# A change to a kernel

A Trainium2 kernel in raw Bass. Each change is traced through the code before it is run; then its result is given, and at the end why.

## The inputs

From the reference program:

~~~python
D_MODEL = 1024
BATCH = 1
SEQ = 256
DEPTH = 2
N_NSA_HEADS = 8
N_NSA_KV = 2
NSA_GROUP = N_NSA_HEADS // N_NSA_KV
N_SB_HEADS = 4
N_FOX_HEADS = 4
HEAD_DIM = D_MODEL // (N_NSA_HEADS + N_SB_HEADS + N_FOX_HEADS)
MIX_WIDTH = (N_NSA_HEADS + N_SB_HEADS + N_FOX_HEADS) * HEAD_DIM
ROPE_DIM = HEAD_DIM // 4
ROPE_THETA = 500000.0
CMP_BLOCK = 32
CMP_STRIDE = 16
CMP_HIDDEN = HEAD_DIM
SEL_BLOCK = 64
SEL_TOPK = 16
WINDOW = 512
Q_BLOCK = 128
SEL_Q_BLOCK = 32
MEM_LEN = 256
N_MEM_HEADS = 4
MEM_HEAD_DIM = 64
D_FF = 2816
CONV_WIDTH = 3
EPS = 1e-6
NSA_Q = N_NSA_HEADS * HEAD_DIM
NSA_KV = N_NSA_KV * HEAD_DIM
NSA_GATES = 3 * N_NSA_HEADS
SB_W = N_SB_HEADS * HEAD_DIM
FOX_W = N_FOX_HEADS * HEAD_DIM
IN_COLS = NSA_Q + 6 * NSA_KV + NSA_GATES + 3 * SB_W + 3 * FOX_W + N_FOX_HEADS
GRID_W = 64
CTX_LEN = 256
N_MIXERS = 2
RET_HEADS = 4
RET_QK_DIM = D_MODEL // RET_HEADS
RET_V_DIM = 2 * D_MODEL // RET_HEADS
RET_CHUNK = 128
DECAY_EXP_FWD = 5.0
DECAY_EXP_BWD = 5.5
def setup_inputs(seed=0):
    out = dict(first_inputs(seed))
    for name, value in second_inputs(seed + 1).items():
        if name != "x":
            out[name + "_2"] = value
    return out
def setup_inputs(seed=0):
    import zlib
    import numpy as np
    out = dict(_drawn_inputs(seed))
    spreads = {}
    factors = {'norm_mix': 3.144,
     'b_forget': 3.522,
     'cmp_pe_k': 8.0,
     'norm_cross': 8.0,
     'norm_mem': 8.0,
     'conv_b': 4.748,
     'norm_mix_2': 3.9,
     'norm_ffn_2': 6.535,
     'final_norm_2': 2.715}
    for name, (base, spread) in spreads.items():
        noise = np.random.default_rng([zlib.crc32(name.encode()), seed]).standard_normal(out[name].shape)
        drawn = base * np.exp(spread * noise) if base else spread * noise
        out[name] = __import__('jax').numpy.asarray(drawn.astype(out[name].dtype))
    for name, factor in factors.items():
        out[name] = (out[name] * factor).astype(out[name].dtype)
    return out
~~~

## The kernel

This version passes the check below. Parts that the changes do not touch are left out, as marked.

~~~python
import numpy as np
from contextlib import ExitStack
import concourse.bass as bass
from concourse import mybir
S = 256
D = 1024
KB = D // 128
DEPTH = 2
DH = 64
D_FF = 2816
FB = D_FF // 128
NC_BLK = 16
# ... lines 13 to 56 left out
V_CW = _take(DEPTH * 2 * FB * 3)
# ... lines 58 to 131 left out
class Chain:
    def __init__(self, eng, sem):
        self.eng, self.sem, self.n, self.i, self.per = eng, sem, 0, None, 0
    def value(self):
        return self.n if self.i is None else self.i * self.per + self.n
    def link(self, ins):
        ins.then_inc(self.sem, 1)
        self.n += 1
        self.eng.wait_ge(self.sem, self.value())
# ... lines 141 to 145 left out
def transformer(nc, xT_d, memT_d, ctxT_d, cond_d, stream_d, vecs_d, const_d, rope1_d, rope2_d, decay_d,
                gw_d, w1_d, w2_d, out_d):
# ... lines 148 to 150 left out
    with ctx:
        def sb(name, shape, dt=F32):
            return ctx.enter_context(nc.sbuf_tensor(name, shape, dt))
        def sem(name):
            return ctx.enter_context(nc.semaphore(name))
# ... lines 156 to 162 left out
        scr2 = sb("scr2", [128, 4, S])
        rms = sb("rms", [128, S])
        rstd = sb("rstd", [128, S])
        rstd_m = sb("rstd_m", [128, S])
# ... lines 167 to 172 stand in the diff
        gw = sb("gw", [128, KB, 28])
        gwh = sb("gwh", [128, KB, 28], F32R)
        gwl = sb("gwl", [128, KB, 28], F32R)
        gates = sb("gates", [128, 2, 24])
# ... lines 177 to 181 left out
        w2 = sb("w2", [64, 2, DH])
# ... lines 183 to 228 left out
        acc = [ctx.enter_context(nc.psum_tensor(f"acc{i}", [128, 512], F32)) for i in range(4)]
        proj = [ctx.enter_context(nc.psum_tensor(f"proj{i}", [128, 512], F32)) for i in range(2)]
        ob = [ctx.enter_context(nc.psum_tensor(f"ob{i}", [128, 512], F32)) for i in range(2)]
        misc = ob[1]
# ... lines 233 to 236 left out
        in_x, in_x2, in_mem, in_vec, in_ones, in_const, in_ctx = (
            sem(n) for n in ("in_x", "in_x2", "in_mem", "in_vec", "in_ones", "in_const", "in_ctx"))
        in_rope1, in_rope2, in_gw, in_w1v, in_w1k, in_w2 = (
            sem(n) for n in ("in_rope1", "in_rope2", "in_gw", "in_w1v", "in_w1k", "in_w2"))
        in_decay = [sem("in_decay0"), sem("in_decay1")]
        arrived = [sem(f"arrived{r}") for r in range(RING)]
        loaded = sem("loaded")
        consumed = sem("consumed")
        wh_ready = sem("wh_ready")
        mm_done = sem("mm_done")
        bank_free = [sem("bank_free0"), sem("bank_free1")]
        sq_ready, sq_used, rms_ready = sem("sq_ready"), sem("sq_used"), sem("rms_ready")
        t_ready, nh_ready, nl_ready = sem("t_ready"), sem("nh_ready"), sem("nl_ready")
        x_ready = sem("x_ready")
        a_chain, v_chain, p_chain = sem("a_chain"), sem("v_chain"), sem("p_chain")
        setup_a, setup_v, setup_p = sem("setup_a"), sem("setup_v"), sem("setup_p")
        gwh_ready, gwl_ready, gate_mm, gates_ready, fa_ready, fl_ready, fw_ready, cc_mm, cc_ready = (
            sem(n) for n in ("gwh_ready", "gwl_ready", "gate_mm", "gates_ready", "fa_ready", "fl_ready", "fw_ready", "cc_mm", "cc_ready"))
        rope_mm, cos_done, rope_done = sem("rope_mm"), sem("cos_done"), sem("rope_done")
        turn_mm, turned = sem("turn_mm"), sem("turned")
        kb_ready, part_mm, part_ready, hid_mm, hid_ready, cmp_mm, kc_ready, vc_ready, zero_ready = (
            sem(n) for n in ("kb_ready", "part_mm", "part_ready", "hid_mm", "hid_ready", "cmp_mm", "kc_ready", "vc_ready", "zero_ready"))
        cs_mm, cs_ready, ce_ready, pc_ready, pct_mm, pct_ready = (
            sem(n) for n in ("cs_mm", "cs_ready", "ce_ready", "pc_ready", "pct_mm", "pct_ready"))
        sc_ready, max_ready, exp_ready, p_ready, t_mm, pt_ready, pv_done = (
            sem(n) for n in ("sc_ready", "max_ready", "exp_ready", "p_ready", "t_mm", "pt_ready", "pv_done"))
        ln_ready, sp_ready, cut_ready = (sem(n) for n in ("ln_ready", "sp_ready", "cut_ready"))
        oh_ready, ol_ready = sem("oh_ready"), sem("ol_ready")
        tap_ready, silu_ready, prod_ready, fh_ready, fl2_ready = (
            sem(n) for n in ("tap_ready", "silu_ready", "prod_ready", "fh_ready", "fl2_ready"))
        in_cond, mod_ready, ret_sc, ret_w, ret_o, ret_sq, ret_ms, ret_rms, ret_t, ret_h, ret_l = (
# ... lines 268 to 273 stand in the diff
            for j in range(4):
                for g in range(2):
                    for branch in (1, 2):
                        out.append(dict(kind="soft", b=j, g=g, q=P[64 * g:64 * g + 64, j, :],
                                        k=P[64 * g:64 * g + 64, 8 + branch, :], v=2 * (branch - 1),
# ... lines 279 to 285 left out
        def units_memory():
            return finish([dict(kind="full", b=h // 2, g=h % 2, q=mq[64 * (h % 2):64 * (h % 2) + 64, h // 2, :],
                                k=mk[64 * (h % 2):64 * (h % 2) + 64, h // 2, :], v=2 * (h // 2), gate=None, first=True)
                           for h in range(4)])
        def finish(units):
            for n, u in enumerate(units):
                u["ends"] = n + 1 == len(units) or units[n + 1]["b"] != u["b"]
                u["starts"] = n == 0 or units[n - 1]["b"] != u["b"]
            return units
        def count(units, kinds):
            return sum(u["kind"] in kinds for u in units)
# ... lines 297 to 302 left out
        def loop(eng, steps, step, chain=None, per=0, peel=False):
# ... lines 304 to 314 left out
        def _(sp):
# ... lines 316 to 350 left out
        def _(act):
# ... lines 352 to 354 left out
            def split(r, s):
                act.wait_ge(loaded, r + 1)
                A(WH[:, s, :], ring[:, r % RING, :], ACT.Copy).then_inc(wh_ready, 1)
            def weights(k, evac=None, per=0, peel=False, before=None, tail=None, after=None):
                st = TABLE[k]
                def step(i, last):
                    for s in range(2):
# ... lines 362 to 364 left out
                        if before:
                            before(i, s)
# ... lines 367 to 380 left out
            def upper(step, count):
                act.wait_ge(prod_ready, count)
                A(FH[:, step, :], prod[:], ACT.Copy).then_inc(fh_ready, 1)
            def copy_to(dst, scale=1.0):
                def evac(i, s):
                    A(dst(i * 2 + s), proj[s][:, 0:S], ACT.Copy, scale=scale).then_inc(bank_free[s], 1)
# ... lines 387 to 423 left out
            def x_is(count):
                act.wait_ge(x_ready, count)
            def attend(units):
                u0, U = n["u"], len(units)
                def exps(v):
                    u, un = u0 + v, units[v]
                    if un["kind"] == "stick":
                        act.wait_ge(sc_ready, u + 1)
                        act.wait_ge(t_mm, u - 1)
                        p = scr1[:, 2 * (u % 2):2 * (u % 2) + 2, :].rearrange("p a n -> p (a n)")[:, 0:384]
                        chain.link(A(p, acc[u % 2][:, 0:384], ACT.Abs))
                        chain.link(A(p, p, ACT.Exp, scale=-1.0))
                        A(p, p, ACT.Ln, bias=1.0).then_inc(ln_ready, 1)
                        n["stick"] += 1
                        return
                    act.wait_ge(max_ready, n["soft"] + 1)
                    if u >= 2:
                        act.wait_ge(t_mm, u - 1)
                    for qt, (c, w) in enumerate(((0, 256), (256, 256)) if un["kind"] == "full" else ((0, 128), (128, 256))):
                        ins = A(scr1[:, 2 * (u % 2):2 * (u % 2) + 2, :].rearrange("p a n -> p (a n)")[:, c:c + w],
                                acc[u % 2][:, c:c + w], ACT.Exp, bias=nmax[:, u % 2, qt:qt + 1],
                                accum_out=sums[:, u % 2, qt:qt + 1])
                    ins.then_inc(exp_ready, 1)
                    n["soft"] += 1
                def turned_copy(v):
                    u, un = u0 + v, units[v]
                    act.wait_ge(t_mm, u + 1)
                    if u >= 2:
                        act.wait_ge(pv_done, u - 1)
                    w = 512 if un["kind"] == "full" else 384
                    dst = scr2[:, 2 * (u % 2):2 * (u % 2) + 2, :].rearrange("p a n -> p (a n)")[:, 0:w]
                    if un["kind"] == "stick":
                        A(dst, acc[u % 2][:, 0:w], ACT.Exp).then_inc(pt_ready, 1)
                    else:
                        A(dst, acc[2 + u % 2][:, 0:w], ACT.Copy).then_inc(pt_ready, 1)
                def out_block(v):
                    act.wait_ge(pv_done, u0 + v + 1)
                    A(AH[:, units[v]["b"], 0, :], ob[n["o"] % 2][:, 0:S], ACT.Copy).then_inc(oh_ready, 1)
                    n["o"] += 1
                exps(0)
                for v in range(U):
                    if v + 1 < U:
                        exps(v + 1)
                    turned_copy(v)
                    if v and units[v - 1]["ends"]:
                        out_block(v - 1)
                out_block(U - 1)
                n["u"] += U
# ... lines 472 to 477 stand in the diff
                        square(x, 0, kb)
                    act.wait_ge(in_x2, 16)
# ... lines 480 to 498 stand in the diff
                    A(mqkb[:], const[:, C_MQK:C_MQK + 128], ACT.Copy)
                    A(mkqb[:], const[:, C_MKQ:C_MKQ + 128], ACT.Copy)
                def memory_squares(step):
                    if step == 0:
                        act.wait_ge(in_mem, 16)
# ... lines 504 to 509 stand in the diff
                        for kb in (2 * step - 4, 2 * step - 3):
                            high(n["split"], kb, sel=1)
                weights(k0, copy_to(lambda j: P[:, j, :], DH ** -0.5), after=memory_squares if i == 0 else None)
                weights(k0 + 1, copy_to(lambda j: P[:, 8 + j, :]), after=memory_high)
                n["split"] += 1
                def mem_kv(step, s):
                    A((mk if step == 0 else mq)[:, s, :], proj[s][:, 0:S], ACT.Copy).then_inc(bank_free[s], 1)
# ... lines 517 to 526 left out
                for t, (dst, bank) in enumerate(((Vt[:, 0:4, :], proj[0]), (Vt[:, 4:8, :], proj[1]), (Vt[:, 8:12, :], ob[0]),
                                                 (Vm[:], acc[0]))):
                    act.wait_ge(turn_mm, 4 * i + t + 1)
                    A(dst, bank[:].rearrange("p (a n) -> p a n", a=4), ACT.Copy).then_inc(turned, 1)
# ... lines 531 to 536 left out
                A(CC[:], misc[:, 0:S], ACT.Copy).then_inc(cc_ready, 1)
# ... lines 538 to 543 left out
                A(csum[:, 0, :], proj[0][:, 0:DH], ACT.Copy).then_inc(part_ready, 1)
                act.wait_ge(part_mm, 2 * i + 2)
                A(csum[:, 1, :], proj[1][:, 0:DH], ACT.Copy).then_inc(part_ready, 1)
                act.wait_ge(hid_mm, 2 * i + 1)
                A(hidv[:], acc[0][0:64, 0:2 * NC_BLK].rearrange("p (g n) -> p g n", g=2).unsqueeze(2).to_broadcast([64, 2, 8, NC_BLK]),
                  ACT.Silu).then_inc(hid_ready, 1)
                act.wait_ge(hid_mm, 2 * i + 2)
                A(hidk[:], acc[1][0:64, 0:2 * NC_BLK].rearrange("p (g n) -> p g n", g=2), ACT.Silu).then_inc(hid_ready, 1)
                act.preload_act_table_set("natural_log_exp_and_others")
                act.wait_ge(cmp_mm, 2 * i + 2)
                A(kcmp[:], misc[:, 0:NC_BLK], ACT.Copy).then_inc(kc_ready, 1)
# ... lines 555 to 557 left out
                A(PcT[:], proj[1][:, 0:S], ACT.Copy).then_inc(pct_ready, 1)
                attend(units_first())
# ... lines 560 to 563 left out
                attend(units_memory())
# ... lines 565 to 567 left out
                def up(step, s):
# ... lines 569 to 572 left out
                    w2 = vecs[:, bass.ds(V_CW + i * 2 * FB * 3 + 2 * 2 * FB + j, 1)]
# ... lines 574 to 576 left out
                    A(cv[:, s, :], proj[s][:, 0:S], ACT.Identity, bias=cb, scale=w2).then_inc(tap_ready, 1)
# ... lines 578 to 584 left out
                weights(k0 + 6, up_upper, peel=True, before=up)
# ... lines 586 to 590 left out
            def second_ffn(k, layer, first):
                norm(x, shift=mod_of(layer, 3), squared=True)
                q = n["q"] + 1
                def swiglu(step, s):
                    if s == 0:
                        A(cv[:, 0, :], proj[0][:, 0:S], ACT.Silu).then_inc(bank_free[0], 1)
                    else:
                        act.wait_ge(bank_free[1], step + (q + 1))
                        A(FH[:, step, :], prod[:], ACT.Copy).then_inc(fh_ready, 1)
# ... lines 600 to 613 left out
            def gate(i, s):
                A(G2[:, i * 2 + s, :], proj[s][:, 0:S], ACT.Silu).then_inc(bank_free[s], 1)
            act.preload_act_table(ACT.Silu)
            weights(K + 1, gate)
            def keys(i, s):
                A(K2[:, i * 2 + s, :], proj[s][:], ACT.Copy, scale=256 ** -0.5).then_inc(bank_free[s], 1)
            weights(K + 2, keys)
            def values(i, s):
                act.wait_ge(turn_mm, i * 2 + (4 * DEPTH + s - 1))
                A(scr1[:, 2 * s:2 * s + 2, :].rearrange("p a n -> p (a n)"), proj[s][:], ACT.Copy).then_inc(bank_free[s], 1)
# ... lines 624 to 626 left out
            for h in range(RET_HEADS):
# ... lines 628 to 631 left out
                o = ob if h % 2 == 0 else proj
# ... lines 633 to 636 left out
                A(rms[:], acc[2][:, 0:S], ACT.Sqrt, bias=eps, scale=1.0 / 512).then_inc(ret_rms, 1)
                act.wait_ge(ret_t, h + 1)
                A(AH[:, 2 * h:2 * h + 2, :, :].rearrange("p a b n -> p (a b) n"), G2[:, 4 * h:4 * h + 4, :], ACT.Copy).then_inc(ret_h, 1)
# ... lines 640 to 645 left out
            def conv_in(i, s):
                if s == 0:
                    act.wait_ge(bank_free[1], i + (q + 1))
                    A(cv[:, 0, :], proj[0][:, 0:S], ACT.Copy).then_inc(bank_free[0], 1)
# ... lines 650 to 652 left out
            def conv_gate(i, s):
                A(cv[:, s, :], CU[:, i * 2 + s, 1:S + 1], ACT.Copy,
                  scale=vecs[:, bass.ds(i * 2 + (V_CW2 + KB + s), 1)]).then_inc(tap_ready, 1)
            def conv_upper(i, s):
                act.wait_ge(bank_free[s], i + (q2 + 2))
                A(FH[:, i * 2 + s, :], prod[:], ACT.Copy).then_inc(fh_ready, 1)
            weights(K + 8, conv_upper, before=conv_gate)
# ... lines 660 to 664 left out
        def _(dve):
            V = nc.vector
            chain = Chain(dve, v_chain)
            n = dict(norm=0, split=0, q=0, u=0, soft=0, stick=0, o=0, tap=0, pair=0, gated=0, x=0, bank=0)
            def split(r, p, s):
                dve.wait_ge(wh_ready, p + 1)
                V.tensor_tensor(WL[:, s, :], ring[:, r % RING, :], WH[:, s, :].bitcast(F32), ALU.subtract).then_inc(consumed, 1)
# ... lines 672 to 680 left out
            def residual(gate):
                for b in range(4):
                    n["bank"] += 1
                    dve.wait_ge(bank_done, n["bank"])
                    if gate is None:
                        V.tensor_tensor(x[:, 2 * b:2 * b + 2, :], x[:, 2 * b:2 * b + 2, :],
                                        acc[b][:].rearrange("p (a n) -> p a n", a=2), ALU.add).then_inc(x_ready, 1)
                        n["x"] += 1
                        continue
                    for kb in (2 * b, 2 * b + 1):
                        V.scalar_tensor_tensor(out=x[:, kb, :], in0=acc[b][:, kb % 2 * S:kb % 2 * S + S], scalar=gate[:, kb:kb + 1],
# ... lines 692 to 694 left out
            def weights(k, evac=None, per=0, peel=False, before=None, gate=None, into_x=False, after=None):
                st = TABLE[k]
                def part(i, last):
# ... lines 698 to 702 left out
                    for s in range(2):
                        if last and s == 1 and into_x:
                            residual(gate)
                        if before:
                            dve.wait_ge(mm_done, i * 2 + (st["p0"] + s + 1))
                            before(i, s)
# ... lines 709 to 712 left out
                        if evac:
                            if not before:
# ... lines 715 to 739 left out
            def lower(step, count):
                dve.wait_ge(fh_ready, count)
                V.tensor_tensor(FL[:, step, :], prod[:], FH[:, step, :].bitcast(F32), ALU.subtract).then_inc(fl2_ready, 1)
# ... lines 743 to 751 left out
            def low(m, kb, sel=0, shift=None):
                dve.wait_ge(nh_ready, 8 * m + kb + 1)
                hi = AH[:, kb, sel, :].bitcast(F32)
                if shift is None:
                    V.tensor_tensor(AL[:, kb, sel, :], scr2[:, kb % 4, :], hi, ALU.subtract).then_inc(nl_ready, 1)
                else:
                    V.scalar_tensor_tensor(out=AL[:, kb, sel, :], in0=scr2[:, kb % 4, :], scalar=shift[:, kb:kb + 1],
                                           in1=hi, op0=ALU.add, op1=ALU.subtract).then_inc(nl_ready, 1)
# ... lines 760 to 774 left out
            def attend(units):
                u0, U = n["u"], len(units)
# ... lines 777 to 779 left out
                def first(v):
                    u, un = u0 + v, units[v]
# ... lines 782 to 784 left out
                    for qt, (c, w) in enumerate(((0, 256), (256, 256)) if un["kind"] == "full" else ((0, 128), (128, 256))):
                        ins = V.tensor_reduce(nmax[:, u % 2, qt:qt + 1], acc[u % 2][:, c:c + w], AX.X, ALU.max, negate=True)
                    ins.then_inc(max_ready, 1)
                def second(v):
                    u, un = u0 + v, units[v]
                    if un["kind"] == "stick":
                        dve.wait_ge(ln_ready, n["stick"] + 1)
                        V.scalar_tensor_tensor(out=prob(u)[:, 0:384], in0=acc[u % 2][:, 0:384], scalar=0.0, in1=prob(u)[:, 0:384],
# ... lines 793 to 806 left out
                def out_block(v):
                    dve.wait_ge(oh_ready, n["o"] + 1)
                    b = units[v]["b"]
                    V.tensor_tensor(AL[:, b, 0, :], ob[n["o"] % 2][:, 0:S], AH[:, b, 0, :].bitcast(F32), ALU.subtract).then_inc(ol_ready, 1)
                    n["o"] += 1
                first(0)
                for v in range(U):
# ... lines 814 to 816 left out
                    if v >= 2 and units[v - 2]["ends"]:
                        out_block(v - 2)
                for v in (U - 2, U - 1):
                    if units[v]["ends"]:
# ... lines 821 to 826 left out
            for i in range(DEPTH):
                k0 = i * len(FIRST)
                if i == 0:
                    dve.wait_ge(in_vec, 16)
                    split(0, 0, 0)
                    dve.wait_ge(in_x, 16)
                    dve.wait_ge(in_x2, 16)
# ... lines 834 to 844 stand in the diff
                        for kb in (2 * step - 6, 2 * step - 5):
                            low(m, kb, sel=1)
                    if 1 <= step <= 4:
                        for kb in (2 * step - 2, 2 * step - 1):
                            scaled(m, memT, vecs[:, V_MEM + i * KB:V_MEM + (i + 1) * KB], kb, rstd_m)
# ... lines 850 to 859 left out
                chain.link(V.scalar_tensor_tensor(out=fw[:, :, 32:36], in0=fu[:], scalar=0.0, in1=fl[:], op0=ALU.min, op1=ALU.subtract))
                V.tensor_scalar(fw[:, :, 0:4], fw[:, :, 32:36], -1.0, None, ALU.mult).then_inc(fw_ready, 1)
                for part, (b0, nb, banks) in enumerate(((0, 4, (0, 1)), (8, 3, (2, 3)))):
                    dve.wait_ge(rope_mm, 2 * i + part + 1)
                    for c, bank in enumerate(banks):
                        w = min(2, nb - 2 * c)
                        V.tensor_tensor(scr1[:, 2 * c:2 * c + w, :], acc[bank][:, 0:w * S].rearrange("p (a n) -> p a n", a=w),
# ... lines 867 to 873 left out
                V.tensor_tensor(VCb[:].rearrange("p j (g e) -> p j g e", g=2),
                                ob[0][:, 0:128].rearrange("p (g e) -> p g e", g=2).unsqueeze(1).to_broadcast([128, 4, 2, 64]),
# ... lines 876 to 878 left out
                for g in range(2):
                    chain.link(V.tensor_tensor(cs[:, :, 4 * g:4 * g + 4, :],
                                               proj[g][:, 0:128].rearrange("p (t h n) -> p t h n", t=2, h=4),
# ... lines 882 to 885 left out
                V.tensor_tensor(cs[:], cs[:], cmx[:].unsqueeze(3).to_broadcast([128, 2, 8, NC_BLK]), ALU.subtract).then_inc(cs_ready, 1)
# ... lines 887 to 892 left out
                attend(units_first())
# ... lines 894 to 897 left out
                attend(units_memory())
# ... lines 899 to 902 left out
                def up(step, s):
# ... lines 904 to 906 left out
                    chain.link(V.scalar_tensor_tensor(out=cv[:, s, 1:S], in0=proj[s][:, 0:S - 1], scalar=vecs[:, bass.ds(j + (cw + 2 * FB), 1)],
                                                      in1=cv[:, s, 1:S], op0=ALU.mult, op1=ALU.add))
                    V.scalar_tensor_tensor(out=cv[:, s, 2:S], in0=proj[s][:, 0:S - 2], scalar=vecs[:, bass.ds(j + cw, 1)],
# ... lines 910 to 919 left out
                weights(k0 + 6, up_lower, per=2, peel=True, before=up)
# ... lines 921 to 943 left out
            def second_ffn(k, layer):
# ... lines 945 to 947 left out
                def product(step, s):
# ... lines 949 to 952 left out
                    V.tensor_tensor(prod[:], cv[:, 0, :], proj[1][:, 0:S], ALU.mult).then_inc(bank_free[1], 1)
# ... lines 954 to 956 left out
                weights(k, swiglu, before=product)
# ... lines 958 to 967 left out
            def turned_out(i, s, m):
                dve.wait_ge(turn_mm, m)
                V.tensor_copy(V2[:, :, bass.ds(i * 256 + s * 128, 128)], acc[s][:].rearrange("p (a n) -> p a n", a=4)).then_inc(turned_v, 1)
# ... lines 971 to 987 left out
            for what in (Q2, K2):
                for h in range(RET_HEADS):
                    dve.wait_ge(rope_mm, 2 * DEPTH + rot + 1)
                    sc = scr2[:, 2 * (rot % 2):2 * (rot % 2) + 2, :]
                    chain.link(V.tensor_tensor(sc, acc[2 + rot % 2][:].rearrange("p (a n) -> p a n", a=2),
# ... lines 993 to 997 left out
            def decayed(h):
# ... lines 999 to 1002 left out
                for b in range(2):
                    V.tensor_tensor(scr1[:, 2 * b:2 * b + 2, :].rearrange("p a n -> p (a n)"), acc[b][:],
                                    D2[:, h % 2, 512 * b:512 * b + 512], ALU.mult).then_inc(ret_w, 1)
            decayed(0)
            for h in range(RET_HEADS):
                o = ob if h % 2 == 0 else proj
# ... lines 1009 to 1020 left out
                V.tensor_tensor(AL[:, 2 * h:2 * h + 2, :, :].rearrange("p a b n -> p (a b) n"), g4, hi.bitcast(F32),
                                ALU.subtract).then_inc(ret_l, 1)
# ... lines 1023 to 1029 left out
            def conv_in(i, s):
                if s == 1:
                    dve.wait_ge(bank_free[0], i + (q + 2))
                    V.tensor_tensor(CU[:, i, 1:S + 1], cv[:, 0, :], proj[1][:, 0:S], ALU.mult).then_inc(bank_free[1], 1)
# ... lines 1034 to 1036 left out
            def conv_gate(i, s):
# ... lines 1038 to 1042 left out
                V.tensor_tensor(prod[:], cv[:, s, :], proj[s][:, 0:S], ALU.mult).then_inc(bank_free[s], 1)
            def conv_lower(i, s):
                dve.wait_ge(fh_ready, i * 2 + (n["gated"] + s + 1))
                V.tensor_tensor(FL[:, i * 2 + s, :], prod[:], FH[:, i * 2 + s, :].bitcast(F32), ALU.subtract).then_inc(fl2_ready, 1)
                dve.wait_ge(fl2_ready, i * 2 + (n["gated"] + s + 1))
            weights(K + 8, conv_lower, per=4, before=conv_gate)
            n["gated"] += 8
            weights(K + 9, gate=mod_of(1, 2), into_x=True)
            second_ffn(K + 10, 1)
            norm(x, vecs[:, V_FINAL:V_FINAL + KB], final=(ybuf, y_ready))
# ... lines 1053 to 1058 stand in the diff
                if i:
                    pool.wait_ge(mm_done, TABLE[i * len(FIRST)]["p0"])
                G.memset(rows_k[:], 0.0).then_inc(zero_ready, 1)
                pool.wait_ge(nl_ready, 8 * (4 * i + 2))
                G.memset(scr2[:], 0.0).then_inc(zero_ready, 1)
                pool.wait_ge(zero_ready, 2 * i + 2)
                def compressed_rows(which, blk, out):
                    pe0 = V_PE + (2 * i + which) * CMP_L
                    for g in range(2):
                        own = slice(64 * g, 64 * g + 64)
                        src = P[own, blk, :].rearrange("p (n r) -> p r n", r=16)
                        for half in range(2):
                            ins = G.tensor_tensor(out[own, 16 * half:16 * half + 16, NC_BLK * g:NC_BLK * g + N_CMP], src[:, :, half:half + N_CMP],
# ... lines 1072 to 1074 left out
                    pool.wait_ge(kb_ready, 8 * i + (4 if which else 8))
# ... lines 1076 to 1078 left out
                for part, (b0, nb) in enumerate(((0, 4), (8, 3))):
                    pool.wait_ge(rope_mm, 2 * i + part + 1)
                    G.tensor_tensor(P[:, b0:b0 + nb, :], P[:, b0:b0 + nb, :],
# ... lines 1082 to 1084 left out
                u0 = i * (len(units_first()) + len(units_memory()))
                for v, un in enumerate(units_first()):
                    if un["kind"] == "stick":
# ... lines 1088 to 1091 left out
                        G.affine_select(out=d, in_=d, pattern=[[0, 2], [1, 128]], compare_op=ALU.is_gt, fill=0.0,
# ... lines 1093 to 1096 left out
            for what in (Q2, K2):
                for h in range(RET_HEADS):
                    pool.wait_ge(rope_mm, 2 * DEPTH + rot + 1)
                    G.tensor_tensor(what[:, 2 * h:2 * h + 2, 0:S], what[:, 2 * h:2 * h + 2, 0:S],
# ... lines 1101 to 1103 left out
            G.memset(CU[:, :, 0:1], 0.0).then_inc(p_chain, 1)
            G.memset(CU[:, :, S + 1:S + 2], 0.0).then_inc(p_chain, 1)
            pool.wait_ge(p_chain, links + 2)
            pool.sem_inc(setup_p, 1)
        @block.tensor
        def _(pe):
            T = nc.tensor
# ... lines 1111 to 1116 stand in the diff
                return WL[:, s, 128 * t:128 * t + 128]
            def sum_squares(kb):
                pe.wait_ge(sq_ready, 8 * n["norm"] + kb + 1)
                mm(misc[:, 0:S], ones, scr1[:, kb % 4, :], kb == 0, kb == KB - 1).then_inc(sq_used, 1)
            def norm(split=True):
# ... lines 1122 to 1127 stand in the diff
                q = n["q"] + 1
                normed = 8 * (n["split"] - 1)
                def step(i):
                    for s in range(2):
                        pe.wait_ge(wh_ready, i * 2 + (st["p0"] + s + 1))
                        pe.wait_ge(bank_free[s], i + q)
                        for kb in range(KB):
                            mm(proj[s][:, 0:w], upper(s, kb), hi(kb), kb == 0, False)
                            mm(proj[s][:, 0:w], upper(s, kb), lo(kb), False, False)
                        pe.wait_ge(consumed, piece_place(st, i, s) + 1)
                        for kb in range(KB):
                            ins = mm(proj[s][:, 0:w], lower(s, kb), hi(kb), False, kb == KB - 1)
                        ins.then_inc(mm_done, 1)
                def first_step():
# ... lines 1142 to 1144 left out
                    for kb in range(KB):
                        pe.wait_ge(nh_ready, normed + kb + 1)
                        for s in range(2):
                            mm(proj[s][:, 0:w], upper(s, kb), hi(kb), kb == 0, False)
                        pe.wait_ge(nl_ready, normed + kb + 1)
                        for s in range(2):
                            mm(proj[s][:, 0:w], upper(s, kb), lo(kb), False, False)
                    for s in range(2):
                        pe.wait_ge(consumed, piece_place(st, 0, s) + 1)
                        for kb in range(KB):
                            ins = mm(proj[s][:, 0:w], lower(s, kb), hi(kb), False, kb == KB - 1)
# ... lines 1156 to 1170 left out
            def add(k, hi, lo, after_first=None):
                st = TABLE[k]
                def half(t):
                    return acc[t // 2][:, t % 2 * S:t % 2 * S + S]
# ... lines 1175 to 1184 left out
                def last_step(i, first):
# ... lines 1186 to 1201 left out
                    pe.wait_ge(bank_done, n["bank"] + 4)
                    pe.sem_inc(mm_done, 1)
                    n["bank"] += 4
# ... lines 1205 to 1210 left out
                    with pe.Fori(1, st["steps"] - 1) as i:
                        step(i, False)
                    last_step(st["steps"] - 1, False)
            def add_gated(k, done, blocks):
# ... lines 1215 to 1221 stand in the diff
                    return buf[:, 2 * (u % 2):2 * (u % 2) + 2, :].rearrange("p a n -> p (a n)")
                def scores(v):
                    u, un = u0 + v, units[v]
                    bank = acc[u % 2]
                    if v >= 2:
                        if units[v - 2]["kind"] == "stick":
# ... lines 1228 to 1231 left out
                    if un["kind"] == "stick":
                        mm(bank[:, 0:256], k[:, 0:128], q, True, False)
                        mm(bank[:, 256:384], k[:, 128:256], q[:, 128:256], False, False).then_inc(sc_ready, 1)
                        return
                    for qt, (c, w) in enumerate(((0, 256), (256, 256)) if un["kind"] == "full" else ((0, 128), (128, 256))):
                        ins = mm(bank[:, c:c + w], q[:, 128 * qt:128 * qt + 128], k[:, 0:w], True, un["kind"] == "full")
                        if un["kind"] == "fox":
                            h = un["h"]
                            mm(bank[:, c:c + w], const[:, C_ID + h:C_ID + h + 1].to_broadcast([128, 128]), CC[:, 0:w], False, False)
                            mm(bank[:, c:c + w], CC[:, 128 * qt:128 * qt + 128],
                               const[:, C_ID + 32 + h:C_ID + 33 + h].to_broadcast([128, w]), False, False)
                        if un["kind"] != "full":
                            ins = mm(bank[:, c + w - 128:c + w], identb[:], mqkb[:], False, True)
                    ins.then_inc(sc_ready, 1)
                def turn(v):
                    u, un = u0 + v, units[v]
                    if un["kind"] == "stick":
                        pe.wait_ge(cut_ready, sum(w["kind"] == "stick" for w in units[:v + 1]) + n["stick"])
                        sp = flat(scr1, u)
                        mm(acc[u % 2][:, 0:256], const[:, C_NTRI:C_NTRI + 128], sp[:, 0:256], False, False)
                        mm(acc[u % 2][:, 128:256], const[:, C_NONE:C_NONE + 128], sp[:, 256:384], False, False)
                        mm(acc[u % 2][:, 256:384], const[:, C_NTRI:C_NTRI + 128], sp[:, 256:384], False, False)
                        mm(acc[u % 2][:, 0:128], identb[:], mkqb[:], False, False)
                        mm(acc[u % 2][:, 256:384], identb[:], mkqb[:], False, True).then_inc(t_mm, 1)
# ... lines 1256 to 1260 left out
                    for src, dst in blocks:
                        ins = T.transpose(acc[2 + u % 2][:, dst:dst + 128], flat(scr1, u)[:, src:src + 128], ident)
                    ins.then_inc(t_mm, 1)
                def values(v):
                    u, un = u0 + v, units[v]
                    bank = ob[(n["o"]) % 2]
                    if un["starts"]:
                        if n["o"] >= 2:
                            pe.wait_ge(ol_ready, n["o"] - 1)
                        if before:
                            before(un, bank)
# ... lines 1272 to 1275 left out
                    mm(bank[g:g + 64, 0:256], vt[:, un["v"], g:g + 64], pt[:, 0:256], un["first"], False)
                    if un["kind"] == "full":
                        ins = mm(bank[g:g + 64, 0:256], vt[:, un["v"] + 1, g:g + 64], pt[:, 256:512], False, True)
                    else:
                        ins = mm(bank[g:g + 64, 128:256], vt[:, un["v"] + 1, g:g + 64], pt[:, 256:384], False, True)
                    ins.then_inc(pv_done, 1)
                    if un["ends"]:
# ... lines 1283 to 1288 stand in the diff
                        scores(v + 2)
                    values(v)
                n["u"] += U
# ... lines 1292 to 1297 stand in the diff
            XM = lambda buf: (lambda kb: buf[:, kb, :, :].rearrange("p a n -> p (a n)"))
            for i in range(DEPTH):
                k0 = i * len(FIRST)
                norm()
                def memory_sums(step):
# ... lines 1303 to 1315 left out
                pe.wait_ge(gwl_ready, i + 1)
                if i == 0:
                    pe.wait_ge(in_const, 16)
                for t in range(2):
                    for kb in range(KB):
                        a, b = AH[:, kb, 0, 128 * t:128 * t + 128], AL[:, kb, 0, 128 * t:128 * t + 128]
                        dst = misc[:, 28 * t:28 * t + 28]
                        mm(dst, a, gwh[:, kb, :], kb == 0, False)
                        mm(dst, a, gwl[:, kb, :], False, False)
                        ins = mm(dst, b, gwh[:, kb, :], False, kb == KB - 1)
# ... lines 1326 to 1328 left out
                for t, bank in enumerate((proj[0], proj[1], ob[0], acc[0])):
                    for c in range(4):
                        blk = 4 * t + c
                        src = mq[:, c // 2, 128 * (c % 2):128 * (c % 2) + 128] if t == 3 else \
                            P[:, 16 + blk // 2, 128 * (blk % 2):128 * (blk % 2) + 128]
                        ins = T.transpose(bank[:, 128 * c:128 * c + 128], src, ident)
                    ins.then_inc(turn_mm, 1)
                pe.wait_ge(turned, 4 * i + 4)
                for part, blocks in enumerate((((0, 0), (1, 0), (2, 1), (3, 1)), ((8, 2), (9, 2), (10, 3)))):
# ... lines 1338 to 1343 stand in the diff
                mm(misc[:, 128:256], fw[:, 0, :], ones, True, False)
                mm(misc[:, 128:256], fw[:, 1, :], tri, False, True).then_inc(cc_mm, 1)
                def partial_sums(turn, rows, weights, bank):
                    pe.wait_ge(in_w1k if turn else in_w1v, 32 * (i + 1))
                    pe.wait_ge(kb_ready, 8 * i + 4 * (turn + 1))
                    for l in range(CMP_L):
                        t = 32 * (l % 4)
                        ins = mm(bank[t:t + 32, 0:DH], rows[:, l, :], weights[:, l, :], l < 4, l >= CMP_L - 4)
                    ins.then_inc(part_mm, 1)
                def hidden(turn, bank):
# ... lines 1354 to 1359 stand in the diff
                hidden(1, acc[1])
                pe.wait_ge(in_w2, 32 * (i + 1))
                pe.wait_ge(hid_ready, 2 * i + 1)
                for g in range(2):
                    ins = mm(ob[0][:, 64 * g:64 * g + 64], hidv[:, g, :, :].rearrange("p h n -> p (h n)"), w2[:, 1, :], True, True)
# ... lines 1365 to 1367 left out
                for g in range(2):
                    ins = mm(misc[64 * g:64 * g + 64, 0:NC_BLK], w2[:, 0, :], hidk[:, g, :], True, True)
                ins.then_inc(cmp_mm, 1)
                pe.wait_ge(kc_ready, i + 1)
                pe.wait_ge(rope_done, 2 * i + 1)
                for t in range(2):
                    for h in range(8):
                        g, j = h // 4, h % 4
# ... lines 1376 to 1381 stand in the diff
                ins.then_inc(pct_mm, 1)
                def compressed(un, bank):
                    if un["b"] < 4:
                        pe.wait_ge(pct_ready, i + 1)
                        pe.wait_ge(vc_ready, i + 1)
                        mm(bank[:, 0:S], VCb[:, un["b"], :], PcT[:], True, False)
                attend(units_first(), compressed)
                pe.wait_ge(ol_ready, n["o"] - KB + 2)
                add(k0 + 3, lambda s0, s: AH[:, s0 * 2 + s, 0, :], lambda s0, s: AL[:, s0 * 2 + s, 0, :],
# ... lines 1391 to 1399 stand in the diff
                make(k0 + 6, X(AH), X(AL), fresh=True)
                add_gated(k0 + 7, FB * i, FB)
            K = DEPTH * len(FIRST)
            def second_ffn(k, gated):
# ... lines 1404 to 1412 left out
            def turn_values(s, m):
                if m is not None:
                    pe.wait_ge(turned_v, m)
                for c in range(4):
                    src = scr1[:, 2 * s + c // 2, 128 * (c % 2):128 * (c % 2) + 128]
                    ins = T.transpose(acc[s][:, 128 * c:128 * c + 128], src, ident)
# ... lines 1419 to 1421 left out
            def values_step(i, first):
                for s in range(2):
                    pe.wait_ge(wh_ready, i * 2 + (st["p0"] + s + 1))
                    pe.wait_ge(bank_free[s], i + q)
                    for kb in range(KB):
                        mm(proj[s][:], upper(s, kb), XM(AH)(kb), kb == 0, False)
                        mm(proj[s][:], upper(s, kb), XM(AL)(kb), False, False)
                    pe.wait_ge(consumed, piece_place(st, i, s) + 1)
                    for kb in range(KB):
                        ins = mm(proj[s][:], lower(s, kb), XM(AH)(kb), False, kb == KB - 1)
# ... lines 1432 to 1436 left out
            with pe.Fori(2, 8) as i:
                for s in range(2):
                    pe.wait_ge(wh_ready, i * 2 + (st["p0"] + s + 1))
                    pe.wait_ge(bank_free[s], i + q)
                    for kb in range(KB):
                        mm(proj[s][:], upper(s, kb), XM(AH)(kb), kb == 0, False)
                        mm(proj[s][:], upper(s, kb), XM(AL)(kb), False, False)
                    pe.wait_ge(consumed, piece_place(st, i, s) + 1)
                    for kb in range(KB):
                        ins = mm(proj[s][:], lower(s, kb), XM(AH)(kb), False, kb == KB - 1)
# ... lines 1447 to 1454 left out
            for what in (Q2, K2):
                for h in range(RET_HEADS):
                    if rot >= 2:
                        pe.wait_ge(rope_done, 2 * DEPTH + rot - 1)
                    for c in range(2):
                        ins = mm(acc[2 + rot % 2][:, c * S:c * S + S], rope2[:, 0:128], what[:, 2 * h + c, 0:S], True, True)
# ... lines 1461 to 1464 left out
            def ret_scores(h):
                if h:
                    pe.wait_ge(ret_w, 2 * h)
                for jt in range(4):
                    for c in range(2):
                        ins = mm(acc[jt // 2][:, jt % 2 * S:jt % 2 * S + S], K2[:, 2 * h + c, 128 * jt:128 * jt + 128], Q2[:, 2 * h + c, :],
                                 c == 0 and jt % 2 == 0, c == 1)
                ins.then_inc(ret_sc, 1)
            def ret_norm(h):
                for b in range(4):
# ... lines 1475 to 1477 left out
                    ins = mm(acc[2][:, 0:S], ones, scr2[:, b, :], b == 0, b == 3)
                ins.then_inc(ret_ms, 1)
            ret_scores(0)
            for h in range(RET_HEADS):
                o = ob if h % 2 == 0 else proj
# ... lines 1483 to 1514 left out
def layout(inp):
# ... lines 1516 to 1551 left out
        for step in range(st["steps"]):
# ... lines 1553 to 1564 left out
    for i in range(DEPTH):
        for which, name in ((0, "cmp_pe_k"), (1, "cmp_pe_v")):
            at = V_PE + (2 * i + which) * CMP_L
# ... lines 1568 to 1571 left out
    gw = np.stack([np.concatenate([a["w_in"][i][:, 1280:1304], a["w_in"][i][:, f0:]], 1).reshape(KB, 128, 28).transpose(1, 0, 2)
                   for i in range(DEPTH)])
    w1 = np.stack([np.stack([a[n_][i].transpose(1, 0, 2) for n_ in ("cmp_wk1", "cmp_wv1")]) for i in range(DEPTH)])
    w2 = np.stack([np.stack([a[n_][i] for n_ in ("cmp_wk2", "cmp_wv2")]) for i in range(DEPTH)])
    return dict(xT=features_first(a["x"][0]), memT=features_first(a["mem"][0]), ctxT=features_first(a["ctx_2"][0]),
                cond=np.ascontiguousarray(np.stack([a["c_2"][0], a["c_ctx_2"]])), stream=stream, vecs=v, const=constants(), rope1=rope_first(), rope2=rope_second(), decay=decays().reshape(RET_HEADS, 128, 4 * S),
                gw=np.ascontiguousarray(gw), w1=np.ascontiguousarray(w1), w2=np.ascontiguousarray(w2))
# ... lines 1579 to 1589 left out
~~~

## The check

Each version is built for the chip and then run in the instruction-level simulator with its race detector on. The run must end, and the outputs must be finite and agree with the reference within bounds. A version can fail by a data race, a semaphore race, a deadlock, NaN or inf, wrong values, a read of memory that it has not written, or a refusal by the build. The simulator fills memory that was never written with NaN and refuses most reads of bytes that still belong to an earlier tile.

## Change 1, to the kernel above

~~~diff
--- before.py
+++ after.py
@@ -167,6 +167,7 @@
         rms_m = rms
         vecs = sb("vecs", [128, NV])
         const = sb("const", [128, NCONST])
+        still = sb("still", [128, 512], BF16)
         identb = sb("identb", [128, 128], BF16)
         mqkb = sb("mqkb", [128, 128], BF16)
         mkqb = sb("mkqb", [128, 128], BF16)
@@ -268,6 +269,7 @@
             sem(n) for n in ("in_cond", "mod_ready", "ret_sc", "ret_w", "ret_o", "ret_sq", "ret_ms", "ret_rms", "ret_t", "ret_h", "ret_l"))
         y_ready, out_done, turned_v = sem("y_ready"), sem("out_done"), sem("turned_v")
         bank_done = sem("bank_done")
+        still_ready = sem("still_ready")
         block = ctx.enter_context(nc.Block())
         def units_first():
             out = []
@@ -472,6 +474,10 @@
             act.preload_act_table(ACT.Sqrt)
             for i in range(DEPTH):
                 k0 = i * len(FIRST)
+                def small_weights():
+                    act.dma_start(gw[:], gw_d[i]).then_inc(in_gw, 16)
+                    for which in range(2):
+                        act.dma_start(w2[:, which, :], w2_d[i, which]).then_inc(in_w2, 16)
                 if i == 0:
                     act.wait_ge(in_x, 16)
                     for kb in range(4):
@@ -480,19 +486,16 @@
                     for kb in range(4, KB):
                         square(x, 0, kb)
                     norm(x, squared=True, between=lambda s: split(s, s))
+                    small_weights()
                     act.dma_start(crow[:], cond_d[0:1, :].to_broadcast([128, PIECE])).then_inc(in_cond, 16)
                     act.dma_start(crow_ctx[:], cond_d[1:2, :].to_broadcast([128, PIECE])).then_inc(in_cond, 16)
                 else:
+                    small_weights()
                     norm(x, squared=True)
-                act.dma_start(gw[:], gw_d[i]).then_inc(in_gw, 16)
-                for which in range(2):
-                    act.dma_start(w2[:, which, :], w2_d[i, which]).then_inc(in_w2, 16)
                 act.wait_ge(mm_done, TABLE[k0]["p0"])
                 for which, dst, arrival in ((1, W1v, in_w1v), (0, W1k, in_w1k)):
                     for g in range(2):
                         act.dma_start(dst[64 * g:64 * g + 64, :, :], w1_d[i, which]).then_inc(arrival, 16)
-                act.wait_ge(in_gw, 16 * (i + 1))
-                A(gwh[:], gw[:], ACT.Copy).then_inc(gwh_ready, 1)
                 if i == 0:
                     act.wait_ge(in_const, 16)
                     A(identb[:], ident, ACT.Copy)
@@ -504,6 +507,9 @@
                     for kb in (2 * step, 2 * step + 1):
                         square(memT, n["norm"], kb)
                 def memory_high(step):
+                    if step == 0:
+                        act.wait_ge(in_gw, 16 * (i + 1))
+                        A(gwh[:], gw[:], ACT.Copy).then_inc(gwh_ready, 1)
                     if step == 1 and i == 0:
                         root(rms_m)
                     if 2 <= step <= 5:
@@ -834,11 +840,12 @@
                 norm(x, vecs[:, V_MIX + i * KB:V_MIX + (i + 1) * KB])
                 if i == 0:
                     split(1, 1, 1)
-                dve.wait_ge(gwh_ready, i + 1)
-                V.tensor_tensor(gwl[:], gw[:], gwh[:].bitcast(F32), ALU.subtract).then_inc(gwl_ready, 1)
                 weights(k0)
                 def memory_norm(step):
                     m = n["split"]
+                    if step == 5:
+                        dve.wait_ge(gwh_ready, i + 1)
+                        V.tensor_tensor(gwl[:], gw[:], gwh[:].bitcast(F32), ALU.subtract).then_inc(gwl_ready, 1)
                     if step == 1 and i == 0:
                         root(rstd_m)
                     if step >= 3:
@@ -1053,6 +1060,7 @@
         @block.gpsimd
         def _(pool):
             G = nc.gpsimd
+            G.memset(still[:], 0.0).then_inc(still_ready, 1)
             links = 0
             stick = 0
             for i in range(DEPTH):
@@ -1111,6 +1119,9 @@
             n = dict(norm=0, split=0, q=0, u=0, soft=0, o=0, bank=0)
             def mm(out, lhsT, rhs, start, stop):
                 return T.matmul(out, lhsT, rhs, start=start, stop=stop, skip_group_check=True)
+            def turn_over(count, bank=ob[0]):
+                for _ in range(count):
+                    mm(bank[:], still[:, 0:128], still[:], True, True)
             def upper(s, t):
                 return WH[:, s, 128 * t:128 * t + 128]
             def lower(s, t):
@@ -1122,6 +1133,7 @@
                 n["split"] += split
                 for kb in range(KB):
                     sum_squares(kb)
+                turn_over(14)
                 n["norm"] += 1
             def make(k, hi, lo, w=S, fresh=False, after=None):
                 st = TABLE[k]
@@ -1215,7 +1227,7 @@
                 pe.wait_ge(fl2_ready, done + 2)
                 add(k, lambda s0, s: FH[:, s0 * 2 + s, :], lambda s0, s: FL[:, s0 * 2 + s, :],
                     after_first=lambda: pe.wait_ge(fl2_ready, done + blocks))
-            def attend(units, before=None):
+            def attend(units, before=None, fill=0):
                 u0, U = n["u"], len(units)
                 softs = [n["soft"] + sum(w["kind"] != "stick" for w in units[:v + 1]) for v in range(U)]
                 def flat(buf, u):
@@ -1283,6 +1295,7 @@
                         n["o"] += 1
                 scores(0)
                 scores(1)
+                turn_over(fill, acc[3])
                 for v in range(U):
                     turn(v)
                     if v + 2 < U:
@@ -1292,6 +1305,8 @@
                 n["soft"] = softs[-1]
                 n["stick"] += sum(w["kind"] == "stick" for w in units)
             n["stick"] = 0
+            pe.wait_ge(still_ready, 1)
+            turn_over(16)
             pe.wait_ge(in_ones, 16)
             X = lambda buf: (lambda kb: buf[:, kb, 0, :])
             M = lambda buf: (lambda kb: buf[:, kb, 1, :])
@@ -1338,6 +1353,7 @@
                     for c, (blk, bank) in enumerate(blocks):
                         ins = mm(acc[bank][:, c % 2 * S:c % 2 * S + S], const[:, C_ROT:C_ROT + 128], P[:, blk, :], True, True)
                     ins.then_inc(rope_mm, 1)
+                turn_over(14, proj[1])
                 pe.wait_ge(fw_ready, i + 1)
                 tri = const[:, C_TRI:C_TRI + 128]
                 mm(misc[:, 0:128], fw[:, 0, :], tri, True, True)
@@ -1354,6 +1370,7 @@
                     pe.wait_ge(part_ready, 2 * i + turn + 1)
                     mm(bank[0:64, 0:2 * NC_BLK], csum[:, turn, :], const[:, C_SUM4:C_SUM4 + 2 * NC_BLK], True, True).then_inc(hid_mm, 1)
                 partial_sums(0, rows_v, W1v, proj[0])
+                turn_over(14, proj[1])
                 partial_sums(1, rows_k, W1k, proj[1])
                 pe.wait_ge(rope_done, 2 * i + 2)
                 hidden(0, acc[0])
@@ -1376,6 +1393,7 @@
                         ins = mm(proj[g][:, (t * 4 + j) * NC_BLK:(t * 4 + j + 1) * NC_BLK],
                                  P[64 * g:64 * g + 64, j, 128 * t:128 * t + 128], kcmp[64 * g:64 * g + 64, :], True, True)
                 ins.then_inc(cs_mm, 1)
+                turn_over(14, acc[3])
                 pe.wait_ge(pc_ready, i + 1)
                 for t in range(2):
                     ins = T.transpose(proj[1][:, 128 * t:128 * t + 128], cs[:, t, :, :].rearrange("p h n -> p (h n)"), ident)
@@ -1391,9 +1409,10 @@
                     after_first=lambda: pe.wait_ge(ol_ready, n["o"]))
                 norm()
                 make(k0 + 4, X(AH), X(AL), fresh=True)
+                turn_over(6)
                 pe.wait_ge(bank_free[0], n["q"] + 1)
                 pe.wait_ge(bank_free[1], n["q"] + 1)
-                attend(units_memory())
+                attend(units_memory(), fill=8)
                 pe.wait_ge(ol_ready, n["o"])
                 add(k0 + 5, lambda s0, s: AH[:, s0 * 2 + s, 0, :], lambda s0, s: AL[:, s0 * 2 + s, 0, :])
                 norm()
~~~

### Trace

1. Hunks in order.
 - SBUF tensor `still` [128, 512] BF16 is added, 1024 bytes per partition.
 - Semaphore `still_ready` is added.
 - ACT: the DMAs into `gw` and `w2` become `small_weights()`. At i=0 it follows `norm`; at i=1 it precedes `norm`.
 - ACT: the wait on `in_gw` and the copy into `gwh` move to `memory_high` step 0.
 - DVE: the wait on `gwh_ready` and the `gwl` subtraction move to `memory_norm` step 5.
 - Pool: a memset of `still` increments `still_ready`.
 - PE: `turn_over(count, bank=ob[0])` is added. It runs 14 times in `norm`, 16 at the start on `ob[0]`, 14 after the rope matmuls on `proj[1]`, 14 between the partial sums on `proj[1]`, 14 after `cs_mm` on `acc[3]`, 6 after `make(k0 + 4)` on `ob[0]`, and 8 in the memory `attend` on `acc[3]`.

2. Operands of `mm(bank[:], still[:, 0:128], still[:], True, True)`: stationary 128x128 bf16, moving 128x512 bf16, output 128x512 fp32, which is 2048 bytes and one bank. The Trainium skill gives 512 fp32 columns and one bank per matmul, so the shape is legal. The memset is on Pool into SBUF. One KiB and one semaphore are small growth; the full sums cannot be formed from the printed lines.

3. Is `still` written before its first read? Pool's first instruction is `G.memset(still[:], 0.0).then_inc(still_ready, 1)`. PE executes `pe.wait_ge(still_ready, 1)` before `turn_over(16)`, the first reader, and nothing writes it again. The memset waits on nothing, so PE cannot stall there.

4. Moved DMA at i=0. `small_weights()` follows the same `norm` as before, and `gw`, `w2` are fresh. Counts: `in_gw` reaches 16, `in_w2` 32, matching `16 * (i + 1)` and `32 * (i + 1)`; i=1 gives 32 and 64.

5. Moved DMA at i=1: can it overwrite layer 0's `gw` or `w2` while they are still read? Readers of `gw` are the ACT copy and the DVE subtraction. That subtraction increments `gwl_ready`, on which PE waits before the gate matmuls and everything later. Readers of `w2` are the PE matmuls ending in `cmp_mm`. ACT at i=0 executes `act.wait_ge(cmp_mm, 2 * i + 2)` = 2, with the `w2[:, 1, :]` matmuls earlier on PE, whose matmuls complete in program order. PE reached them only after `gwl_ready` = 1. So one ACT wait covers every old reader, long before the layer 1 DMA. The lost position after `norm` carried no needed order.

6. `gwh` copy in `memory_high` step 0. `weights(k0 + 1, ..., after=memory_high)` supplies it. The evacuation goes to `P[:, 8 + j, :]`, and the last transposed block is P 16+5 = 21, so 14 blocks and 7 steps, 0 to 6. The bodies of `memory_high` already test Python step numbers, so the calls are static. At i=1 the overwrite of `gwh` follows layer 0's PE gate matmuls and the DVE read by the same `cmp_mm` wait.

7. Does `memory_norm` reach step 5? Its low halves are `2 * step - 6, 2 * step - 5` from step 3; kb 6 and 7 need step 6, so steps 3 to 6 are needed and step 5 exists. Its registration line is left out; its pairing with `memory_high` (high parts of kb 0 at step 2, low parts at step 3) places it in the same product. One increment of `gwl_ready` per layer stays.

8. Could the later `gwl` make a cycle? DVE step 5 waits for ACT step 0 of that same product. ACT step 0 waits for a DMA already issued and for its own earlier evacuations, none needing DVE step 5. PE waits `gwl_ready` just before the gate matmuls, after the products whose lines are partly left out. DVE step 5 needs no gate result. No cycle appears. The gate matmuls read `gwh` under `gwl_ready`, and DVE waited `gwh_ready` before it, so both halves are ready.

9. `turn_over(14)` in `norm` on `ob[0]`. `misc = ob[1]`, so the sum that ACT reads is in another bank. Does anybody still read `ob[0]`?
 - First `norm` at i=0: none.
 - After `attend(units_first())`: PE waits `ol_ready` to `n["o"]` inside `add(k0 + 3)`. DVE increments `ol_ready` after reading `ob`, having waited `oh_ready` for the ACT read.
 - After the memory attention: `pe.wait_ge(ol_ready, n["o"])` precedes `add(k0 + 5)`.
 - At i=1 and in the later norms up to the retention, the same drain has passed.
 - After retention: heads 0 and 2 use `ob`. The following norm's `sum_squares` waits `sq_ready`, made from the x that `residual` updated on DVE after the retention output product. That product consumes the `AH`/`AL` written by `ret_h`/`ret_l`. The exact waits are among left-out lines, but this data chain places the norm after both readers.

10. `turn_over(6)` after `make(k0 + 4)` writes `ob[0]` before the `bank_free` waits. Those concern `proj`, which it does not touch. `ob[0]` was drained by the `ol_ready` wait in step 9, and `values` for the memory units comes later in PE order with a start flag.

11. `turn_over(14, proj[1])` after the rope matmuls. The last contents of `proj[1]` were transposes copied by ACT into Vt, and `pe.wait_ge(turned, 4 * i + 4)` precedes the rope matmuls. For i=0 that is 4 and for i=1 it is 8, covering all four copies.

12. `turn_over(14, proj[1])` between the partial sums. ACT then reads `proj[0]`, another bank; `proj[1]` has no reader until `part_mm` reaches 2i+2, which comes after `partial_sums(1, ...)`. Could its has_written bits spoil the sums? The four groups each begin with `l < 4`, a start flag; the Trainium skill says that clears the bank in the quadrant written, and the four quadrants get one each.

13. `turn_over(14, acc[3])` after `cs_mm`. DVE reads `acc[3]` for rope block 10, banks `(2, 3)`. PE executed `pe.wait_ge(rope_done, 2 * i + 2)` before `hidden(0, acc[0])`. Its increment line is left out, but retention reuses `acc[2 + rot % 2]` under `rope_done` alone, so it marks the DVE read finished. `hidden` uses `acc[0]` and `acc[1]`. The DVE read of `proj[g]` meanwhile is in other banks.

14. `turn_over(8, acc[3])` in the memory attention. The last reader was `residual` of `add(k0 + 3)`, b=3, which increments `x_ready`; the squares for `norm` depend on x, and PE waits `sq_ready`. The scores occupy `acc[0]` and `acc[1]`; ACT and DVE read those only. `turn(1)` overwrites `acc[3]` by transposes afterwards in PE order, and `turned_copy` waits `t_mm`. `attend(units_first(), compressed)` has fill 0 and writes nothing.

15. Weighing. No filler result is read. The riskiest new accesses are the `acc[3]` fillers after `cs_mm`, closed by `pe.wait_ge(rope_done, 2 * i + 2)`, and the early `gw`/`w2` DMA at i=1, closed by `act.wait_ge(cmp_mm, 2 * i + 2)`. The remaining doubt is the left-out retention waits and the space total. The forecast is a pass.

Verdict before the run: it passes the check (chance of passing: 88 in 100).

### Result

The version passed the check. It also gave the right result on a Trainium2 chip.

## Why change 1 passed

A near version failed with a data race:

~~~text
PsumBankConflict: PSUM bank conflict (core 0): PE WRITE(ob0) and the earlier DVE READ(ob0) both use PSUM bank 6, partitions 0-31, and nothing orders them: the earlier instruction is DVE instruction #75 and engine PE is only synchronized with DVE instructions through #74.
Prior Instruction I-2936 : DVE TensorTensor wait:S[cmp_mm]>=1 out=[dt.float32@VCb_56_set:[[512, 128], [1, 512]]] in=[dt.float32@ob0_set:[[512, 128], [0, 4], [1, 128]], dt.float32@const_set+1057:[[1097, 128], [1, 8], [0, 64]]] op=AluOpType.mult  update:S[vc_ready]++1
[cut]
~~~

From that version to this one:

~~~diff
--- before.py
+++ after.py
@@ -1228,5 +1228,5 @@
                 add(k, lambda s0, s: FH[:, s0 * 2 + s, :], lambda s0, s: FL[:, s0 * 2 + s, :],
                     after_first=lambda: pe.wait_ge(fl2_ready, done + blocks))
-            def attend(units, before=None):
+            def attend(units, before=None, fill=0):
                 u0, U = n["u"], len(units)
                 softs = [n["soft"] + sum(w["kind"] != "stick" for w in units[:v + 1]) for v in range(U)]
@@ -1296,4 +1296,5 @@
                 scores(0)
                 scores(1)
+                turn_over(fill, acc[3])
                 for v in range(U):
                     turn(v)
@@ -1393,5 +1394,5 @@
                                  P[64 * g:64 * g + 64, j, 128 * t:128 * t + 128], kcmp[64 * g:64 * g + 64, :], True, True)
                 ins.then_inc(cs_mm, 1)
-                turn_over(14)
+                turn_over(14, acc[3])
                 pe.wait_ge(pc_ready, i + 1)
                 for t in range(2):
@@ -1409,7 +1410,8 @@
                 norm()
                 make(k0 + 4, X(AH), X(AL), fresh=True)
+                turn_over(6)
                 pe.wait_ge(bank_free[0], n["q"] + 1)
                 pe.wait_ge(bank_free[1], n["q"] + 1)
-                attend(units_memory())
+                attend(units_memory(), fill=8)
                 pe.wait_ge(ol_ready, n["o"])
                 add(k0 + 5, lambda s0, s: AH[:, s0 * 2 + s, 0, :], lambda s0, s: AL[:, s0 * 2 + s, 0, :])
~~~

The easiest place to break is the filler after `cs_mm`, now `turn_over(14, acc[3])`. Each filler matmul writes all 512 columns of its bank, and PE waits on nothing between the score matmuls and the fillers. The bank must therefore already be free of other engines' reads.

For `acc[3]` it is. Its latest reader is the DVE rope multiply for block 10 (`banks` is `(2, 3)`). PE has already passed `pe.wait_ge(rope_done, 2 * i + 2)` before `hidden(0, acc[0])`. The `rope_done` increment is left out, so which instruction posts it is inferred.

The near version had `turn_over(14)`, whose default bank is `ob[0]`. The message names DVE instruction #75, which reads `ob0` into `VCb` and increments `vc_ready`, while PE is synchronized only through #74. PE first waits on `vc_ready` in `compressed`, after the fillers. Passing `acc[3]` removes that pair; the `VCb` read itself remains, and `pe.wait_ge(vc_ready, i + 1)` still protects it later.

The deciding rule is in the message: two engines on one PSUM bank and partitions need an order. The Trainium skill's PSUM page agrees and calls the overlap `PSUM_COLLISION`. This version was right on the chip; no chip run of the near version is shown.

The trace in hindsight. The forecast was right. Step 13 decided it, closing `acc[3]` with the `rope_done` wait. It did not mention the pending DVE read of `ob[0]` into `VCb`, which makes the bank choice matter. Recounted: 14 blocks give steps 0 to 6, `in_w2` reaches 32 then 64, and `cmp_mm` is awaited at 2 for layer 0. Steps 7, 8, 9 and 13 rested partly on left-out lines: the `memory_norm` registration, the PE order before the gate matmuls, the retention waits and the `rope_done` increment. In step 14, `turn(1)` on `acc[3]` assumes an even unit count before the memory units. The pass settles the space total and the retention order for the simulator; the chip gave the right result.

To carry over. When dummy matmuls are inserted to fill a PE gap, check for the chosen PSUM bank that PE has already waited past every other engine's last read of it, including reads whose completion semaphore PE awaits only later.
